# A change to a kernel

A Trainium2 kernel in Tile for eight cores. Each change is traced through the code before it is run; then its result is given, and at the end why.

## The inputs

From the reference program:

~~~python
D_MODEL = 1024
BATCH = 1
SEQ = 512
DEPTH = 2
CHUNK = 64
N_A_LAYERS = DEPTH // 2
N_B_LAYERS = DEPTH - N_A_LAYERS
POOL_WINDOWS = (2, 4, 8, 16)
N_POOL_GROUPS = len(POOL_WINDOWS)
POOL_GROUP_DIM = D_MODEL // N_POOL_GROUPS
HEAD_DIM = 64
N_HEADS = D_MODEL // HEAD_DIM
N_KV_HEADS = N_HEADS // 8
GROUP = N_HEADS // N_KV_HEADS
WINDOW = 128
WINDOW_CHUNKS = WINDOW // CHUNK
ROPE_THETA = 10000.0
N_EXPERTS = 32
TOP_K = 4
D_FF = D_MODEL // 4
EXPERT_BLOCK = 512
SWIGLU_LIMIT = 7.0
SWIGLU_ALPHA = 1.702
LN_EPS = 1e-5
DEEPNORM_ALPHA = (2.0 * DEPTH) ** 0.25
DEEPNORM_BETA = (8.0 * DEPTH) ** -0.25
kernel_name = "yoco_pool_swa_sink_moe_deepnorm_trunk"
_drawn_inputs = setup_float32
def setup_float32(seed: int = 0) -> dict:
    key = jax.random.key(0)
    ks = jax.random.split(key, 24)
    f32 = jnp.float32
    D = D_MODEL
    sd = D ** -0.5
    nrm = lambda k, shape, s: jax.random.normal(k, shape, f32) * s
    kv_dim = N_KV_HEADS * HEAD_DIM
    w_k = nrm(ks[10], (D, kv_dim), sd)
    w_v = nrm(ks[11], (D, kv_dim), sd * DEEPNORM_BETA)
    return {
        "x": nrm(ks[0], (BATCH, SEQ, D), 1.0),
        "c": nrm(ks[1], (BATCH, D), 1.0),
        "w_ada": nrm(ks[2], (DEPTH, D, 6 * D), sd),
        "b_ada": nrm(ks[3], (DEPTH, 6 * D), 0.01),
        "ln_g": 1.0 + nrm(ks[4], (DEPTH, 2, D), 0.05),
        "ln_b": nrm(ks[5], (DEPTH, 2, D), 0.01),
        "pool_w": nrm(ks[6], (N_A_LAYERS, N_POOL_GROUPS, POOL_GROUP_DIM, POOL_GROUP_DIM),
                       POOL_GROUP_DIM ** -0.5 * DEEPNORM_BETA),
        "pool_scale": 1.0 + nrm(ks[7], (N_A_LAYERS, D), 0.1),
        "w_kv_ada": nrm(ks[8], (D, 2 * D), sd),
        "b_kv_ada": nrm(ks[9], (2 * D,), 0.01),
        "w_kv": jnp.concatenate([w_k, w_v], axis=1),
        "w_q": nrm(ks[12], (N_B_LAYERS, D, N_HEADS * HEAD_DIM), sd),
        "w_o": nrm(ks[13], (N_B_LAYERS, N_HEADS * HEAD_DIM, D),
                    (N_HEADS * HEAD_DIM) ** -0.5 * DEEPNORM_BETA),
        "sinks": nrm(ks[14], (N_B_LAYERS, N_HEADS), 0.5),
        "w_router": nrm(ks[15], (DEPTH, D, N_EXPERTS), sd),
        "b_router": nrm(ks[16], (DEPTH, N_EXPERTS), 0.01),
        "w_up": nrm(ks[17], (DEPTH, N_EXPERTS, D, 2 * D_FF), sd),
        "b_up": nrm(ks[18], (DEPTH, N_EXPERTS, 2 * D_FF), 0.01),
        "w_down": nrm(ks[19], (DEPTH, N_EXPERTS, D_FF, D), D_FF ** -0.5 * DEEPNORM_BETA),
        "b_down": nrm(ks[20], (DEPTH, N_EXPERTS, D), 0.01),
    }
def setup_float32(seed=0):
    import zlib
    import numpy as np
    out = dict(_drawn_inputs(seed))
    spreads = {}
    factors = {'b_ada': 2.686,
     'b_kv_ada': 33.487,
     'sinks': 8.0,
     'b_router': 2.999,
     'b_up': 8.0,
     'b_down': 7.217}
    for name, (base, spread) in spreads.items():
        noise = np.random.default_rng([zlib.crc32(name.encode()), seed]).standard_normal(out[name].shape)
        drawn = base * np.exp(spread * noise) if base else spread * noise
        out[name] = __import__('jax').numpy.asarray(drawn.astype(out[name].dtype))
    for name, factor in factors.items():
        out[name] = (out[name] * factor).astype(out[name].dtype)
    return out
def setup_inputs():
    return {k: jnp.asarray(v).astype(jnp.bfloat16) for k, v in setup_float32(0).items()}
~~~

## The kernel

This version passes the check below. Parts that the changes do not touch are left out, as marked.

~~~python
from contextlib import ExitStack
import ml_dtypes
import numpy as np
import concourse.bass as bass
from concourse import mybir
BF = mybir.dt.bfloat16
F32 = mybir.dt.float32
U32 = mybir.dt.uint32
ALU = mybir.AluOpType
ACT = mybir.ActivationFunctionType
AX = mybir.AxisListType
G8 = [list(range(8))]
C8 = ("core_a", "core_b", "hbm")
ALPHA = 4.0 ** 0.25
EPS = 1e-5
WINS = (2, 4, 8, 16)
def input_shard_spec():
    return {
        "c": (None, C8),
        "w_ada": (None, C8, None),
        "w_kv_ada": (C8, None),
        "w_up": (None, C8, None, None),
        "b_up": (None, C8, None),
        "w_down": (None, C8, None, None),
    }
# ... lines 26 to 45 stand in the diff
    band = np.zeros((2, 128, 4, 2, 64), np.float32)
    for v in range(2):
        for g, w in enumerate(WINS):
            for t in range(64):
                cnt = min(t + 1, w) if v == 0 else w
                base = t if v == 0 else 16 + t
                for j in range(cnt):
                    band[v, base - j, g, 0, t] += 1.0 / cnt
                band[v, base, g, 0, t] -= 1.0
                band[v, base, g, 1, t] = 1.0
    pos = np.arange(512, dtype=np.float32)
    inv = (10000.0 ** (-np.arange(0, 64, 2, dtype=np.float32) / 64)).astype(np.float32)
    ang = pos[:, None] * inv[None, :]
    cos, sin = np.cos(ang), np.sin(ang)
    for r in range(8):
        out[r, :, 0:512] = band[min(r, 1)].reshape(128, 512)
        rope = np.zeros((128, 2, 64), np.float32)
# ... lines 63 to 67 left out
    mask = np.zeros((2, 128), np.float32)
    mask[:, :64] = -1e30
    out[0, :, 768:1024] = mask.reshape(-1)
    return out.view(np.float32)
def kernel(tc, ins, outs):
    nc = tc.nc
    out = outs[0]
    k_st = nc.inline_tensor(_static_pack(), name="k_st")
    k_core = nc.inline_tensor(_core_pack(), name="k_core")
    with ExitStack() as st:
        cp = st.enter_context(tc.tile_pool(name="const", bufs=1))
        wp = st.enter_context(tc.tile_pool(name="wts", bufs=1))
        sp = st.enter_context(tc.tile_pool(name="work", bufs=1))
        rp = st.enter_context(tc.tile_pool(name="rot", bufs=1))
        r2 = st.enter_context(tc.tile_pool(name="rot2", bufs=2))
        st.enter_context(tc.manual_schedule(engines={mybir.EngineType.SP, mybir.EngineType.Pool}))
        pp = st.enter_context(tc.tile_pool(name="psum", bufs=8, space=bass.MemoryType.PSUM))
        def ps(shape=(128, 512), dt=F32):
            return pp.tile(list(shape), dt, tag="ps", name="ps")
        def allgather(dst, src, pat, **sizes):
            with tc.collective(replica_groups=G8, shared_outs=[dst], sems=1) as cc:
                inc = cc.remote_dma_broadcast_einops(dst, src, remote_sem=cc.sems[0], repeat=pat, sizes=sizes or None)
                cc.wait_inc(cc.sems[0], inc, acquire=[dst])
        def pair(ends, how, pat, **sizes):
            with tc.collective(replica_groups=G8, shared_outs=[d for d, _ in ends], sems=2) as cc:
                incs = [cc.remote_dma_broadcast_einops(d, s_, remote_sem=cc.sems[i], sizes=sizes or None, **{how: pat}) for i, (d, s_) in enumerate(ends)]
                for i, (d, _) in enumerate(ends):
                    cc.wait_inc(cc.sems[i], incs[i], acquire=[d])
        def alltoall(dst, src, pat, **sizes):
            with tc.collective(replica_groups=G8, shared_outs=[dst], sems=1) as cc:
                inc = cc.remote_dma_broadcast_einops(dst, src, remote_sem=cc.sems[0], rearrange=pat, sizes=sizes or None)
                cc.wait_inc(cc.sems[0], inc, acquire=[dst])
        def load(dst, src, eng=None):
            (eng or nc.sync).dma_start(out=dst, in_=src)
        def gate(ap):
            load(gt[0:1, 0:8], ap)
        gt = cp.tile([1, 8], F32, name="gt")
        warm = cp.tile([128, 1], F32, name="warm")
        nc.vector.memset(warm[:], 0.0)
        nc.scalar.activation(warm[:], warm[:], ACT.Tanh)
        c_sb = cp.tile([128, 1], BF, name="c_sb")
        load(c_sb[:], ins["c"].rearrange("o p -> p o"))
        wada0 = wp.tile([128, 5120], BF, tag="wada", name="wada")
        load(wada0[:, 0:2048], ins["w_ada"][0, :, 1024:3072])
        vr1 = cp.tile([112, 128], BF, name="vr1")
        load(vr1[0:96, :], ins["b_ada"].rearrange("l (j f) -> (l j) f", f=128), nc.scalar)
        load(vr1[96:112, :], ins["b_kv_ada"].rearrange("(j f) -> j f", f=128), nc.scalar)
        vr2 = cp.tile([72, 128], BF, name="vr2")
        load(vr2[0:32, :], ins["ln_g"].rearrange("l i (j f) -> (l i j) f", f=128), nc.scalar)
        load(vr2[32:64, :], ins["ln_b"].rearrange("l i (j f) -> (l i j) f", f=128), nc.scalar)
        load(vr2[64:72, :], ins["pool_scale"].rearrange("l (j f) -> (l j) f", f=128), nc.scalar)
        Wg = sp.tile([128, 4, 2, 256], BF, tag="P", name="Wg")
        load(Wg[:], ins["pool_w"][0].rearrange("g (k p) d -> p g k d", p=128), nc.scalar)
        pid = nc.sync.partition_id()
        vpid = nc.vector.partition_id()
        is0 = nc.sync.snap(pid == 0)
        xpool = rp.tile([80, 1024], BF, tag="z", name="xpool")
        load(xpool[:], ins["x"][0, bass.ds(nc.s_assert_within(pid * 64 - 16 + is0 * 16, 0, 432), 80), :])
# ... lines 126 to 149 stand in the diff
        wkv = wp.tile([128, 8, 256], BF, name="wkv")
        wkvs = wp.tile([128, 8, 128], BF, name="wkvs")
        sinkt = cp.tile([128, 4, 2], BF, name="sinkt")
# ... lines 153 to 159 stand in the diff
            load_dn(0, range(4))
            load(bdn[:], ins["b_down"].rearrange("l e d -> e l d"))
# ... lines 162 to 168 stand in the diff
            for pr in range(2):
                load(sinkt[pr * 64:(pr + 1) * 64],
# ... lines 171 to 177 stand in the diff
        def loads3():
            load_up(1, (2, 3))
            load_dn(1, range(4))
# ... lines 181 to 189 stand in the diff
        nc.vector.memset(ones[:], 1.0)
        onesd = cp.tile([128, 128], F32, name="onesd")
        nc.vector.memset(onesd[:], 1.0 / 1024)
        onesr = cp.tile([1, 64], F32, name="onesr")
        nc.vector.memset(onesr[:], 1.0)
        onesb = cp.tile([128, 128], BF, name="onesb")
# ... lines 196 to 204 stand in the diff
        bd = cp.tile([128, 2, 2, 128], BF, name="bd")
# ... lines 206 to 211 stand in the diff
        nc.vector.tensor_mul(cf[:, 2:3], cf[:, 1:2], c_sb[:])
        chl = cp.tile([128, 2], BF, name="chl")
        nc.vector.tensor_copy(chl[:, 0:1], cf[:, 2:3])
        nc.vector.tensor_sub(chl[:, 1:2], cf[:, 2:3], chl[:, 0:1])
        adac = cp.tile([128, 112], F32, name="adac")
        def ada(ws, c0, nm):
            n = sum(w.shape[-1] for w in ws) // 128
            p = ps((128, n, 2))
            i = 0
            for w in ws:
                for j in range(w.shape[-1] // 128):
                    nc.tensor.matmul(p[:, i, :], lhsT=w[:, j * 128:(j + 1) * 128], rhs=chl[:], start=True, stop=True)
                    i += 1
            src = cp.tile([128, n], F32, name="adas" + nm)
            nc.vector.tensor_reduce(out=src[:], in_=p[:], op=ALU.add, axis=AX.X)
            allp = rp.tile([128, 8, n], F32, tag="zc" if nm == "C" else "adag" + nm, name="adag")
            allgather(allp[:], src[:], "R p f -> S p R f")
            return allp
        def ada_sum(allp, c0):
            n = allp.shape[2]
            nc.vector.tensor_reduce(out=adac[:, c0:c0 + n], in_=allp[:].rearrange("p r n -> p n r"), op=ALU.add, axis=AX.X)
# ... lines 233 to 237 left out
        def bc(col):
            return col.unsqueeze(2).to_broadcast([128, 8, 64])
        def v3(t):
            return t.rearrange("p (k t) -> p k t", k=8)
        def col(nm):
            return cp.tile([128, 8], F32, name=nm)
        gA = ada([wada0[:, 0:2048]], 8, "A")
        gate(gA[0:1, 0, 0:8])
        load(wada0[:, 2048:5120], ins["w_ada"][0, :, 3072:6144])
        load(wr[:], ins["w_router"].rearrange("l (k p) e -> p l k e", p=128))
        load(brt[:], ins["b_router"][:, :].unsqueeze(0))
        loads1()
        vcol = cp.tile([128, 184], F32, name="vcol")
        pvc = ps((128, 184), BF)
        nc.tensor.transpose(pvc[:, 0:112], vr1[:], ident[0:112, 0:112])
        nc.tensor.transpose(pvc[:, 112:184], vr2[:], ident[0:72, 0:72])
# ... lines 254 to 265 left out
        pT = cp.tile([128, 8, 64], BF, name="pT")
        ax = rp.tile([128, 8, 64], F32, tag="base", name="base")
        for b2 in range(2):
            pb = ps((128, 4, 128))
# ... lines 270 to 274 left out
            nc.vector.tensor_mul(pT[:, b2 * 4:b2 * 4 + 4, :], pb[:, :, 0:64], sc1p[:, b2 * 4:b2 * 4 + 4].unsqueeze(2).to_broadcast([128, 4, 64]))
        pm = ps((128, 8, 64))
# ... lines 277 to 282 left out
        wr32 = cp.tile([128, 2, 8, 32], F32, name="wr32")
        nc.scalar.copy(wr32[:], wr[:])
        br32 = cp.tile([1, 2, 32], F32, name="br32")
        nc.scalar.copy(br32[:], brt[:])
        def residual(pm, gate_col, ax):
            z = rp.tile([128, 8, 64], F32, tag="z", name="z")
            p, pr = [ps((64, 1)), ps((64, 1))], ps((128, 64))
            for hf in range(2):
                hs = slice(hf * 4, hf * 4 + 4)
                src = pm[hf][:] if isinstance(pm, list) else pm[:, hs, :]
                nc.vector.tensor_mul(z[:, hs, :], src, gate_col[:, hs].unsqueeze(2).to_broadcast([128, 4, 64]))
                nc.vector.tensor_add(z[:, hs, :], z[:, hs, :], ax[:, hs, :])
                stats(z, hf, p, pr)
            return z, p, pr
        def stats(z, hf, p, pr):
            zh = z[:, hf * 4:hf * 4 + 4, :]
            sq = r2.tile([128, 4, 64], F32, tag="sq", name="sq")
            nc.scalar.activation(sq[:], zh, ACT.Square)
            st = r2.tile([128, 2, 64], F32, tag="st", name="st")
            nc.vector.tensor_reduce(out=st[:, 0, :], in_=zh.rearrange("p k t -> p t k"), op=ALU.add, axis=AX.X)
            nc.vector.tensor_reduce(out=st[:, 1, :], in_=sq[:].rearrange("p k t -> p t k"), op=ALU.add, axis=AX.X)
            for c in range(2):
                nc.tensor.matmul(p[c][:], lhsT=st[:, c, :], rhs=onesd[:, 0:1], start=(hf == 0), stop=(hf == 1))
            nc.tensor.matmul(pr[:], lhsT=onesd[:], rhs=st[:, 0, :], start=(hf == 0), stop=(hf == 1))
        def layernorm(z, p, pr):
# ... lines 308 to 310 left out
            var = nc.vector.scalar_tensor_tensor(out=v[:, 3:4], in0=p[1][:], scalar=EPS, in1=v[:, 2:3], op0=ALU.add, op1=ALU.subtract)
# ... lines 312 to 314 left out
            with tc.issue_after(var.ins):
                nc.vector.tensor_sub(zc[:], z[:], pr[:].unsqueeze(1).to_broadcast([128, 8, 64]))
            dg = rp.tile([64, 64], F32, tag="dg", name="dg")
            nc.vector.tensor_scalar_mul(dg[:], ident[0:64, 0:64], rs[:])
            p3 = ps((128, 1, 64))
            nc.tensor.matmul(p3[:, 0, :], lhsT=onesf[:], rhs=dg[:], start=True, stop=True)
            xh = rp.tile([128, 8, 64], F32, tag="xh", name="xh")
            nc.vector.tensor_mul(xh[:], zc[:], p3[:].to_broadcast([128, 8, 64]))
            return xh
        def affine(dst, xh, A, B, split=0, rows=False):
            for k in range(8):
                o = dst[:, k % 4, k // 4, :] if rows else dst[:, k, :]
                if k < split:
                    nc.scalar.activation(o, xh[:, k, :], ACT.Identity, scale=A[:, k:k + 1], bias=B[:, k:k + 1])
                else:
                    nc.vector.tensor_scalar(out=o, in0=xh[:, k, :], scalar1=A[:, k:k + 1], scalar2=B[:, k:k + 1], op0=ALU.mult, op1=ALU.add)
        def AB(sh, sc, l, i, nm):
            A, B, s1 = col("A" + nm), col("B" + nm), col("S" + nm)
# ... lines 333 to 343 left out
        def router_weights(l, A, B):
            wra = rp.tile([128, 8, 32], F32, tag="wra", name="wra")
            nc.vector.tensor_mul(wra[:], wr32[:, l], A[:].unsqueeze(2).to_broadcast([128, 8, 32]))
            p = ps((1, 32))
# ... lines 348 to 352 left out
        def route(xh, wra, row):
            p = ps((64, 32))
# ... lines 355 to 367 left out
            nc.scalar.activation(e4[:], v8[:, 0:4], ACT.Exp, bias=nm[:], accum_out=sm[:, 0:1])
            i4 = rp.tile([64, 4], F32, tag="i4", name="i4")
            nc.vector.tensor_copy(i4[:], i8[:, 0:4])
            oh = rp.tile([64, 4, 32], F32, tag="oh", name="oh")
            nc.vector.tensor_tensor(out=oh[:], in0=iota32.unsqueeze(1).to_broadcast([64, 4, 32]),
                                    in1=i4[:].unsqueeze(2).to_broadcast([64, 4, 32]), op=ALU.is_equal)
            nc.vector.reciprocal(sm[:, 1:2], sm[:, 0:1])
            nc.vector.tensor_mul(oh[:], oh[:], e4[:].unsqueeze(2).to_broadcast([64, 4, 32]))
            G = rp.tile([64, 32], F32, tag="G", name="G")
            nc.vector.tensor_reduce(out=G[:], in_=oh[:].rearrange("t k e -> t e k"), op=ALU.add, axis=AX.X)
            Gb = rp.tile([64, 32], BF, tag="Gb", name="Gb")
# ... lines 379 to 486 stand in the diff
                    nc.vector.tensor_add(dst, dst, src)
                elif dt % 2:
                    nc.scalar.copy(dst, src)
                else:
                    nc.vector.tensor_copy(dst, src)
        def moe_layer(l, xh, A2, B2, G2, rw, hook=None):
            hb = rp.tile([128, 4, 2, 64], BF, tag="hb", name="hb")
            affine(hb, xh, A2, B2, 3, rows=True)
            Gb = route(xh, *rw)
            pt = ps((128, 4, 128), BF)
            for j in range(4):
                nc.tensor.transpose(pt[:, j, :], hb[:, j], ident)
            hr = rp.tile([128, 512], BF, tag="orow", name="orow")
            nc.scalar.copy(hr[:], pt[:].rearrange("p j d -> p (j d)"))
            hrow = sp.tile([128, 2, 4, 512], BF, tag="hrow", name="hrow")
            Ga = rp.tile([128, 4, 4], BF, tag="Ga", name="Ga")
            outs3 = [hrow[:, 0], hrow[:, 1], Ga[:]]
            with tc.collective(replica_groups=G8, shared_outs=outs3, sems=3) as cc:
                incs = [cc.remote_dma_broadcast_einops(hrow[:, b], hr[b * 64:(b + 1) * 64, :], remote_sem=cc.sems[b],
                                                       repeat="R (q p) f -> S (R p) q f", sizes={"q": 4}) for b in range(2)]
                incs.append(cc.remote_dma_broadcast_einops(Ga[:], Gb[:], remote_sem=cc.sems[2], rearrange="R (q p) (S e) -> S (R p) q e",
                                                           sizes={"q": 4, "e": 4}))
                for i in range(3):
                    cc.wait_inc(cc.sems[i], incs[i], acquire=[outs3[i]])
            if l == 0:
# ... lines 512 to 534 stand in the diff
                for k in range(4):
# ... lines 536 to 545 stand in the diff
        xh = layernorm(*residual(pm, g1s, ax))
        zpp = moe_layer(0, xh, A2, B2, adac[:, 40:48], rw, lambda i: ada_sum(ada(wada1, 48, "C"), 48) if i == 1 else None)
        A1, B1 = AB(adac[:, 48:56], adac[:, 56:64], 0, 1, "1b")
        Ak, Bk = AB(adac[:, 96:104], adac[:, 104:112], 0, 1, "kv")
        A2, B2 = AB(adac[:, 72:80], adac[:, 80:88], 1, 0, "2b")
        nc.gpsimd.tensor_copy(wkvs[:, :, 0:64], wkv[:, :, 64:128])
        nc.gpsimd.tensor_copy(wkvs[:, :, 64:128], wkv[:, :, 0:64])
        xh = layernorm(*zpp)
        hkv = rp.tile([128, 8, 64], BF, tag="hb", name="hb")
        affine(hkv, xh, Ak, Bk, 3)
# ... lines 556 to 558 left out
        pk = ps((128, 2, 64))
# ... lines 560 to 563 left out
        pv = ps((128, 128))
# ... lines 565 to 570 left out
        nc.scalar.copy(msg[:, 128:256], pv[:])
        prk = ps((128, 2, 64))
        nc.tensor.matmul(prk[:], lhsT=perm, rhs=kb[:], start=True, stop=True)
        cosb = ropet[:, 0, :].unsqueeze(1)
        sinb = ropet[:, 1, :].unsqueeze(1)
        kt1 = rp.tile([128, 2, 64], F32, tag="kt1", name="kt1")
        kt2 = rp.tile([128, 2, 64], F32, tag="kt2", name="kt2")
        nc.vector.tensor_mul(kt1[:], pk[:], cosb.to_broadcast([128, 2, 64]))
        nc.vector.tensor_mul(kt2[:], prk[:], sinb.to_broadcast([128, 2, 64]))
        nc.vector.tensor_add(msg[:, 0:128].rearrange("p (s t) -> p s t", s=2), kt1[:], kt2[:])
        kvall = sp.tile([128, 8, 256], BF, tag="hT", name="hT", bufs=2)
        allgather(kvall[:], msg[:], "R p f -> S p R f")
        gate(kvall[0:1, 0, 0:16].bitcast(F32))
        loads3()
        pq = ps((128, 8, 64))
        for j in range(8):
            for k in range(8):
                nc.tensor.matmul(pq[:, j, :], lhsT=wq[k // 4][:, k % 4, j * 128:(j + 1) * 128], rhs=h1[:, k, :], start=(k == 0), stop=(k == 7))
        qb = rp.tile([128, 8, 64], BF, tag="qb", name="qb")
# ... lines 590 to 597 stand in the diff
        nc.vector.tensor_add(qT[:], qt1[:], qt2[:])
        prev = nc.vector.snap((vpid + 7) % 8)
        kp = rp.tile([128, 256], BF, tag="kp", name="kp")
        nc.vector.tensor_copy(kp[:], kvall[:, bass.ds(prev, 1), :].rearrange("p o f -> p (o f)"))
        for kvh in range(2):
            for par in range(2):
                s = kvh ^ par
                rr = slice(par * 64, par * 64 + 64)
                nc.gpsimd.tensor_copy(bd[rr, kvh, par, 64:128], msg[rr, s * 64:(s + 1) * 64])
                nc.vector.tensor_copy(bd[rr, kvh, par, 0:64], kp[rr, s * 64:(s + 1) * 64])
# ... lines 608 to 615 left out
        for b2 in range(2):
            p = ps((128, 2, 256))
            for jj in range(2):
                nc.tensor.matmul(p[:, jj, :], lhsT=ident, rhs=masks, start=(jj == 0), stop=False)
# ... lines 620 to 623 left out
        for b2 in range(2):
            bs = slice(b2 * 4, b2 * 4 + 4)
            pj = psc[b2][:].rearrange("p j (u k) -> p (j u) k", u=2)
            nc.vector.reduce_max(mx[:, bs], pj, axis=AX.X)
            nc.vector.tensor_max(mx[:, bs], mx[:, bs], sinkf[:, bs])
            nmx = r2.tile([128, 4], F32, tag="nmx", name="nmx")
# ... lines 630 to 635 left out
        for b2 in range(2):
            ppt = ps((128, 4, 128), BF)
            for u in range(4):
                nc.tensor.transpose(ppt[:, u, :], P_[:, b2 * 4 + u, :], ident)
            PT = r2.tile([128, 4, 128], BF, tag="th", name="PT")
            nc.vector.tensor_copy(PT[:], ppt[:])
            PTs.append(PT)
        for b2 in range(2):
            bs = slice(b2 * 4, b2 * 4 + 4)
            po = ps((128, 4, 65))
            for u in range(4):
                nc.tensor.matmul(po[:, u, :], lhsT=PTs[b2][:, u, :], rhs=vaug[:, b2, :], start=True, stop=True)
            rs = r2.tile([128, 4], F32, tag="rs", name="rs")
            nc.vector.tensor_add(rs[:].unsqueeze(2), po[:, :, 64:65], sk[:, bs].unsqueeze(2))
            nc.vector.reciprocal(rs[:], rs[:])
            nc.vector.tensor_mul(O[:, bs, :], po[:, :, 0:64], rs[:].unsqueeze(2).to_broadcast([128, 4, 64]))
        pot = ps((128, 4, 128), BF)
        for jj in range(4):
            nc.tensor.transpose(pot[:, jj, :], O[:, 2 * jj:2 * jj + 2, :], ident)
        oT = rp.tile([128, 8, 64], BF, tag="h1", name="oT")
        nc.vector.tensor_copy(oT[:], pot[:].rearrange("d j (r t) -> d (j r) t", r=2))
        pm = ps((128, 8, 64))
# ... lines 658 to 664 left out
        o16 = rp.tile([128, 4, 2, 64], BF, tag="hb", name="hb")
        for k in range(8):
            if k % 4 == 0 or k == 1:
                nc.scalar.activation(o16[:, k % 4, k // 4, :], xh[:, k, :], ACT.Identity, scale=lng(1, 1)[:, k:k + 1], bias=lnb(1, 1)[:, k:k + 1])
                continue
            nc.vector.tensor_scalar(out=o16[:, k % 4, k // 4, :], in0=xh[:, k, :], scalar1=lng(1, 1)[:, k:k + 1], scalar2=lnb(1, 1)[:, k:k + 1],
                                    op0=ALU.mult, op1=ALU.add)
        pt = ps((128, 4, 128), BF)
        for j in range(4):
            nc.tensor.transpose(pt[:, j, :], o16[:, j], ident)
# ... lines 675 to 681 stand in the diff
~~~

## The check

Each version is built for the chip and then run in the instruction-level simulator with its race detector on. The run must end, and the outputs must be finite and agree with the reference within bounds. A version can fail by a data race, a semaphore race, a deadlock, NaN or inf, wrong values, a read of memory that it has not written, or a refusal by the build. The simulator fills memory that was never written with NaN and refuses most reads of bytes that still belong to an earlier tile. Tile gives a tile its slot at its first write; tiles of one tag take their slots in the order in which the code first writes them, while other ready work may be reordered; a deadlock over slots is found when the kernel is built. The race detector takes semaphore waits and drains, with what follows from them, as order. Queue order serves between TensorE's matmuls and transposes, except in the row-tile case below; on another engine it does not order a compute instruction's write after an earlier compute instruction's read, whatever the distance. It also counts as data races, when nothing orders them, two engines on one PSUM bank and 32-partition quadrant, reads included; two matmuls from different row tiles of one tiling mode into one bank and quadrant; and two Pool instructions in which different Q7 cores both read or both write the same 16 partitions, the cores being counted from each operand's start partition. A wait on an engine's compute instruction covers its earlier compute instructions. Most reads of SBUF or PSUM bytes last written under another tensor's name are refused, padding included.

## Change 1, to the kernel above

~~~diff
--- before.py
+++ after.py
@@ -26,20 +26,18 @@
 def _f32cols(a):
     return np.ascontiguousarray(a.astype(np.float32)).view(ml_dtypes.bfloat16)
 def _static_pack():
-    out = np.zeros((128, 2112), ml_dtypes.bfloat16)
+    out = np.zeros((128, 1216), ml_dtypes.bfloat16)
     out[:, 0:128] = np.eye(128)
     for m in range(128):
         out[m + 32 if m % 64 < 32 else m - 32, 128 + m] = 1.0
     out[:, 256:320] = _f32cols(np.tile(np.arange(32, dtype=np.float32), (128, 1)))
-    for e in range(4):
-        g, s = e // 2, e % 2
-        out[e, 320 + s * 512 + g * 256:320 + s * 512 + g * 256 + 256] = 1.0
-    out[:, 1344:1600] = np.arange(1, 257)
+    idx = np.arange(1, 385)
+    out[:, 320:704] = np.where(idx > 256, idx - 512, idx)
     low = np.triu(np.ones((128, 128)), 1)
-    out[:, 1600:1728] = low
-    out[:, 1728:1856] = -(low + np.eye(128))
-    out[:, 1856:1984] = 1.0
-    out[:, 1984:2112] = -1.0
+    out[:, 704:832] = low
+    out[:, 832:960] = -(low + np.eye(128))
+    out[:, 960:1088] = 1.0
+    out[:, 1088:1216] = -1.0
     return out.view(np.float32)
 def _core_pack():
     out = np.zeros((8, 128, 1024), ml_dtypes.bfloat16)
@@ -126,24 +124,25 @@
         kcf = cp.tile([128, 512], F32, name="kcf")
         kc = kcf[:].bitcast(BF)
         load(kcf[:], k_core[bass.ds(pid, 1), :, :].rearrange("o p f -> (o p) f"))
-        kstf = cp.tile([128, 1056], F32, name="kstf")
+        kstf = cp.tile([128, 608], F32, name="kstf")
         kst = kstf[:].bitcast(BF)
         load(kstf[:], k_st[:, :], nc.scalar)
         wr = cp.tile([128, 2, 8, 32], BF, name="wr")
         brt = cp.tile([1, 2, 32], BF, name="brt")
-        bupr = cp.tile([4, 2, 512], BF, name="bupr")
+        bupr = cp.tile([128, 2, 512], BF, name="bupr")
+        nc.gpsimd.memset(bupr[:], 0.0)
         wup, wdn = [], []
         for l in range(2):
             wup.append([])
             wdn.append([])
         def load_up(l, es):
             for e in es:
-                t = wp.tile([128, 8, 512], BF, tag="wup", name="wup", bufs=7)
+                t = wp.tile([128, 8, 512], BF, tag="wup", name="wup", bufs=6)
                 load(t[:], ins["w_up"][l, e].rearrange("(k p) f -> p k f", p=128))
                 wup[l].append(t)
         def load_dn(l, es):
             for e in es:
-                t = wp.tile([128, 2, 1024], BF, tag="wdn", name="wdn", bufs=6)
+                t = wp.tile([128, 2, 1024], BF, tag="wdn", name="wdn", bufs=4)
                 load(t[:], ins["w_down"][l, e].rearrange("(k p) f -> p k f", p=128))
                 wdn[l].append(t)
         bdn = cp.tile([32, 2, 1024], BF, name="bdn")
@@ -153,7 +152,7 @@
         wq, wo = [], []
         wada1 = []
         def loads1():
-            load(bupr[:], ins["b_up"].rearrange("l e f -> e l f"))
+            load(bupr[0:4], ins["b_up"].rearrange("l e f -> e l f"))
             load_up(0, (0,))
         def loads2():
             load_up(0, (1, 2, 3))
@@ -162,7 +161,7 @@
             t = wp.tile([128, 5120], BF, tag="wada", name="wada")
             load(t[:, 0:3072], ins["w_ada"][1, :, 0:3072])
             load(t[:, 3072:5120], ins["w_kv_ada"][:, :])
-            t2 = wp.tile([128, 4096], BF, tag="wup", name="wup", bufs=7)
+            t2 = wp.tile([128, 4096], BF, tag="wup", name="wup", bufs=6)
             load(t2[:, 0:3072], ins["w_ada"][1, :, 3072:6144])
             wada1.extend([t[:, 0:3072], t2[:, 0:3072], t[:, 3072:5120]])
             load(wkv[:], ins["w_kv"].rearrange("(k p) n -> p k n", p=128))
@@ -171,7 +170,7 @@
                      ins["sinks"][0].rearrange("(j r u) -> j r u", r=2, u=2)[:, pr, :].unsqueeze(0).to_broadcast([64, 4, 2]))
             for lst, nm in ((wq, "w_q"), (wo, "w_o")):
                 for hf in range(2):
-                    w_ = wp.tile([128, 4, 1024], BF, tag="wup", name="wup", bufs=7)
+                    w_ = wp.tile([128, 4, 1024], BF, tag="wup", name="wup", bufs=6)
                     load(w_[:], ins[nm][0, hf * 512:(hf + 1) * 512, :].rearrange("(k p) n -> p k n", p=128))
                     lst.append(w_)
             load_up(1, (0, 1))
@@ -181,9 +180,8 @@
         ident = kst[:, 0:128]
         perm = kst[:, 128:256]
         iota32 = kst[0:64, 256:320].bitcast(F32)
-        onehot = kst[0:4, 320:1344].rearrange("k (s c) -> k s c", s=2)
-        iota = kst[:, 1344:1600]
-        prefix = kst[:, 1600:2112].rearrange("p (a m) -> p a m", a=4)
+        iota = kst[:, 320:704]
+        prefix = kst[:, 704:1216].rearrange("p (a m) -> p a m", a=4)
         ropet = kc[:, 512:768].bitcast(F32).rearrange("p (a t) -> p a t", a=2)
         masks = kc[:, 768:1024]
         ones = cp.tile([32, 128], BF, name="ones")
@@ -196,9 +194,9 @@
         nc.vector.memset(onesb[:], 1.0 / 1024)
         onesf = cp.tile([64, 128], F32, name="onesf")
         nc.vector.memset(onesf[:], 1.0)
-        one8 = cp.tile([128, 8], F32, name="one8")
-        nc.vector.memset(one8[:], 1.0)
-        Wt = cp.tile([128, 12], BF, name="Wt")
+        one16 = cp.tile([128, 16], F32, name="one16")
+        nc.vector.memset(one16[:], 1.0)
+        Wt = cp.tile([128, 20], BF, name="Wt")
         nc.vector.memset(Wt[:], 0.0)
         nhalf = cp.tile([64, 1], F32, name="nhalf")
         nc.vector.memset(nhalf[:], -0.5)
@@ -206,6 +204,8 @@
         nc.gpsimd.memset(bd[:], 0.0)
         vaug = cp.tile([128, 2, 65], BF, name="vaug")
         nc.gpsimd.memset(vaug[:, :, 64:65], 1.0)
+        for _ in range(8):
+            nc.vector.memset(ps()[:], 0.0)
         cf = cp.tile([128, 4], F32, name="cf")
         nc.scalar.activation(cf[:, 0:1], c_sb[:], ACT.Tanh, scale=0.5)
         nc.vector.tensor_scalar(out=cf[:, 1:2], in0=cf[:, 0:1], scalar1=0.5, scalar2=0.5, op0=ALU.mult, op1=ALU.add)
@@ -379,108 +379,134 @@
             nc.vector.tensor_scalar_mul(Gb[:], G[:], sm[:, 1:2])
             return Gb
         PE = mybir.EngineType.PE
-        shapes = [bass.ShapeRegisterHandle(PE, g) for g in range(2)]
+        shapes = [bass.ShapeRegisterHandle(PE, i) for i in range(8)]
         def positions(Ga):
-            m = rp.tile([128, 2, 4], F32, tag="m", name="m")
-            gv = Ga[:].rearrange("p q (g s) -> p g q s", s=2)
-            nc.vector.tensor_add(m[:], gv[:, :, :, 0], gv[:, :, :, 1])
-            nc.vector.tensor_scalar(out=m[:], in0=m[:], scalar1=0.0, scalar2=None, op0=ALU.is_gt)
-            nc.vector.tensor_tensor_scan(out=Wt[:, 4:12], data0=one8[:], data1=m[:].rearrange("p g q -> p (g q)"), initial=0.0,
+            m = rp.tile([128, 4, 4], F32, tag="m", name="m")
+            nc.vector.tensor_scalar(out=m[:], in0=Ga[:].rearrange("p q e -> p e q"), scalar1=0.0, scalar2=None, op0=ALU.is_gt)
+            nc.vector.tensor_tensor_scan(out=Wt[:, 4:20], data0=one16[:], data1=m[:].rearrange("p e q -> p (e q)"), initial=0.0,
                                          op0=ALU.mult, op1=ALU.add)
-            W = Wt[:].rearrange("p (g q) -> p g q", q=4)
-            p = ps((128, 2, 2))
+            W = Wt[:].rearrange("p (e q) -> p e q", q=4)
+            p = ps((128, 2, 4))
             for i in range(4):
-                nc.tensor.matmul(p[:, i // 2, :], lhsT=prefix[:, i, :], rhs=W[:, 1 - i % 2:3 - i % 2, 3], start=(i == 0), stop=(i == 3))
-            pos = rp.tile([128, 2, 4], F32, tag="pos", name="pos")
-            nc.vector.tensor_add(pos[:], W[:, 1:3, :], p[:, 0, :].unsqueeze(2).to_broadcast([128, 2, 4]))
+                nc.tensor.matmul(p[:, i // 2, :], lhsT=prefix[:, i, :], rhs=W[:, 1 - i % 2:5 - i % 2, 3], start=(i == 0), stop=(i == 3))
+            cnt = rp.tile([128, 4], F32, tag="cnt", name="cnt")
+            nc.vector.tensor_scalar_max(cnt[:], p[:, 1, :], 1.0)
+            tot = rp.tile([128, 2], F32, tag="tot", name="tot")
+            nc.vector.tensor_reduce(out=tot[:], in_=cnt[:].rearrange("p (g s) -> p g s", s=2), op=ALU.add, axis=AX.X)
+            big = rp.tile([128, 1], F32, tag="big", name="big")
+            nc.vector.tensor_max(big[:], tot[:, 0:1], tot[:, 1:2])
+            lim = rp.tile([128, 1], F32, tag="lim", name="lim")
+            nc.vector.tensor_scalar(out=lim[:], in0=big[:], scalar1=384.0, scalar2=-320.0, op0=ALU.is_gt, op1=ALU.mult)
+            nc.vector.tensor_scalar_add(lim[:], lim[:], 512.0)
+            pos = rp.tile([128, 4, 4], F32, tag="pos", name="pos")
+            nc.vector.tensor_add(pos[:], W[:, 1:5, :], p[:, 0, :].unsqueeze(2).to_broadcast([128, 4, 4]))
             nc.vector.tensor_mul(pos[:], pos[:], m[:])
-            return pos, p
-        def expert_round(l, r, hrow, Gh, pos, cnt, YT, hook=None):
+            return pos, cnt, lim, big
+        def dyn(ap, e):
+            return (ap[:, ::-1] if e % 2 else ap).shape_from_register(shapes[e])
+        def expert_round(l, r, hrow, dg, pos, cnt, lim, YT, hook=None):
+            slot = rp.tile([128, 4, 4], F32, tag="slot", name="slot")
+            cf_ = rp.tile([1, 4], F32, tag="cf_", name="cf_")
+            ci = rp.tile([1, 4], mybir.dt.int32, tag="ci", name="ci")
             if r:
-                posr = rp.tile([128, 2, 4], F32, tag="posr", name="posr")
-                nc.vector.tensor_scalar_add(posr[:], pos[:], -256.0 * r)
-                pos = posr
-            P = sp.tile([128, 4, 2, 256], BF, tag="P", name="P")
-            for q in range(4):
-                for g in range(2):
-                    nc.vector.tensor_scalar(out=P[:, q, g, :], in0=iota, scalar1=pos[:, g, q:q + 1], scalar2=None, op0=ALU.is_equal)
-            ci = rp.tile([1, 2], mybir.dt.int32, tag="ci", name="ci")
-            cf_ = rp.tile([1, 2], F32, tag="cf_", name="cf_")
-            nc.vector.tensor_scalar(out=cf_[:], in0=cnt, scalar1=-256.0 * r, scalar2=256.0, op0=ALU.add, op1=ALU.min)
-            nc.vector.tensor_scalar_max(ci[:], cf_[:], 1.0)
-            hT = sp.tile([128, 8, 512], BF, tag="hT", name="hT", bufs=2)
-            for b in range(2):
-                pd = [ps() for _ in range(4)]
-                for j in range(4):
+                nc.vector.tensor_scalar(out=cf_[:], in0=cnt[0:1, :], scalar1=-192.0 * r, scalar2=192.0, op0=ALU.add, op1=ALU.min)
+                nc.vector.tensor_scalar_max(ci[:], cf_[:], 1.0)
+                posr = rp.tile([128, 4, 4], F32, tag="posr", name="posr")
+                nc.vector.tensor_scalar_add(posr[:], pos[:], -192.0 * r)
+                nc.vector.scalar_tensor_tensor(out=posr[:], in0=posr[:], scalar=0.0, in1=posr[:], op0=ALU.is_gt, op1=ALU.mult)
+                nc.vector.scalar_tensor_tensor(out=slot[:], in0=posr[:], scalar=192.0, in1=posr[:], op0=ALU.is_le, op1=ALU.mult)
+            else:
+                nc.vector.tensor_scalar(out=ci[:], in0=cnt[0:1, :], scalar1=lim[0:1, :], scalar2=None, op0=ALU.min)
+                nc.vector.scalar_tensor_tensor(out=slot[:], in0=pos[:], scalar=lim[:], in1=pos[:], op0=ALU.is_le, op1=ALU.mult)
+            odd = slot[:].rearrange("p (g s) q -> p g s q", s=2)[:, :, 1, :]
+            nc.vector.tensor_scalar(out=odd, in0=odd, scalar1=-1.0, scalar2=385.0, op0=ALU.mult, op1=ALU.add)
+            wrap = rp.tile([128, 4, 4], F32, tag="wrap", name="wrap")
+            nc.vector.tensor_scalar(out=wrap[:], in0=slot[:], scalar1=256.0, scalar2=-512.0, op0=ALU.is_gt, op1=ALU.mult)
+            nc.vector.tensor_add(slot[:], slot[:], wrap[:])
+            n = [nc.tensor.value_load(ci[0:1, e:e + 1], min_val=1, max_val=383) for e in range(4)]
+            nc.tensor.move_shape(shapes[0:4], [[(-1 if e % 2 else 1, n[e])] for e in range(4)])
+            nc.tensor.move_shape(shapes[4:8], [[(0, n[e])] for e in range(4)])
+            P = sp.tile([128, 4, 4, 384], BF, tag="P", name="P")
+            for e in range(4):
+                for q in range(4):
+                    nc.vector.tensor_scalar(out=P[:, e, q, :], in0=iota, scalar1=slot[:, e, q:q + 1], scalar2=None, op0=ALU.is_equal)
+            hT = sp.tile([128, 8, 2, 384], BF, tag="hT", name="hT", bufs=2)
+            for g in range(2):
+                for dt in range(8):
+                    pd = ps((128, 384))
+                    for e in (2 * g, 2 * g + 1):
+                        for q in range(4):
+                            nc.tensor.matmul(dyn(pd[:], e), lhsT=hrow[:, dt // 4, q, (dt % 4) * 128:(dt % 4) * 128 + 128], rhs=dyn(P[:, e, q, :], e),
+                                             start=(q == 0), stop=(q == 3))
+                    if dt % 2 and g:
+                        nc.vector.tensor_copy(hT[:, dt, g, :], pd[:])
+                    else:
+                        nc.scalar.copy(hT[:, dt, g, :], pd[:])
+            a = sp.tile([128, 2, 2, 384], BF, tag="a", name="a")
+            PT = sp.tile([128, 6, 512], BF, tag="PT_", name="PT_")
+            yT = sp.tile([128, 8, 2, 384], BF, tag="hT", name="hT", bufs=2)
+            y = sp.tile([128, 6, 1024], BF, tag="hT", name="hT", bufs=2)
+            bv = bupr[:, l, :].rearrange("e (j m g) -> e j m g", j=2, g=2)
+            def up(g, j):
+                pu = [ps((128, 384)), ps((128, 384))]
+                for gi in range(2):
+                    for e in (2 * g, 2 * g + 1):
+                        wv = wup[l][e][:].rearrange("p k (j m g) -> p k j m g", j=2, g=2)
+                        nc.tensor.matmul(dyn(pu[gi][:], e), lhsT=bv[:, j, :, gi], rhs=ident[:, e:e + 1].to_broadcast([128, 384]).shape_from_register(shapes[4 + e]),
+                                         start=True, stop=False)
+                        for k in range(8):
+                            nc.tensor.matmul(dyn(pu[gi][:], e), lhsT=wv[:, k, j, :, gi], rhs=dyn(hT[:, k, g, :], e), start=False, stop=(k == 7))
+                g_ = r2.tile([128, 384], F32, tag="gq", name="gq")
+                nc.vector.tensor_scalar_min(g_[:], pu[0][:], 7.0)
+                th = r2.tile([128, 384], BF, tag="th", name="th")
+                nc.scalar.activation(th[:], g_[:], ACT.Tanh, scale=0.851)
+                li = r2.tile([128, 384], F32, tag="li", name="li")
+                nc.vector.tensor_scalar(out=li[:], in0=pu[1][:], scalar1=7.0, scalar2=-7.0, op0=ALU.min, op1=ALU.max)
+                nc.vector.scalar_tensor_tensor(out=li[:], in0=li[:], scalar=1.0, in1=g_[:], op0=ALU.add, op1=ALU.mult)
+                nc.vector.scalar_tensor_tensor(out=a[:, j, g, :], in0=th[:], scalar=1.0, in1=li[:], op0=ALU.add, op1=ALU.mult)
+            def scatter(g):
+                for c in range(3):
+                    p = ps()
                     for q in range(4):
-                        nc.tensor.matmul(pd[j][:], lhsT=hrow[:, b, q, j * 128:(j + 1) * 128], rhs=P[:, q], start=(q == 0), stop=(q == 3))
-                    if j % 2:
-                        nc.vector.tensor_copy(hT[:, b * 4 + j, :], pd[j][:])
+                        for e in (2 * g, 2 * g + 1):
+                            nc.tensor.matmul(p[:, q * 128:q * 128 + 128], lhsT=P[:, e, q, c * 128:c * 128 + 128], rhs=dg[:, e, q, :],
+                                             start=(e % 2 == 0), stop=(e % 2 == 1))
+                    nc.scalar.copy(PT[:, g * 3 + c, :], p[:])
+            def down(g):
+                for dt in range(8):
+                    py = ps((128, 384))
+                    for e in (2 * g, 2 * g + 1):
+                        for j in range(2):
+                            nc.tensor.matmul(dyn(py[:], e), lhsT=wdn[l][e][:, j, dt * 128:dt * 128 + 128], rhs=dyn(a[:, j, g, :], e),
+                                             start=(j == 0), stop=(j == 1))
+                    if dt % 2:
+                        nc.vector.tensor_copy(yT[:, dt, g, :], py[:])
                     else:
-                        nc.scalar.copy(hT[:, b * 4 + j, :], pd[j][:])
-            n = [nc.tensor.value_load(ci[0:1, g:g + 1], min_val=1, max_val=256) for g in range(2)]
-            nc.tensor.move_shape(shapes, [[(1, n[0])], [(1, n[1])]])
-            a = sp.tile([128, 2, 2, 512], BF, tag="a", name="a")
-            PT = sp.tile([128, 4, 4, 128], BF, tag="PT_", name="PT_")
-            def gate_rows(s):
-                pg = ps()
-                for g in range(2):
-                    for q in range(4):
-                        nc.tensor.matmul(pg[:, g * 256:g * 256 + 256], lhsT=Gh[:, q, 2 * g + s:2 * g + s + 1].to_broadcast([128, 128]), rhs=P[:, q, g, :],
-                                         start=(g == 0 and q == 0), stop=(g == 1 and q == 3))
-                gr = r2.tile([128, 512], BF, tag="gr", name="gr")
-                nc.scalar.copy(gr[:], pg[:])
-                return gr
-            def transposed(h):
-                pt = ps((128, 2, 4, 128), BF)
-                for i in range(2):
-                    for q in range(4):
-                        nc.tensor.transpose(pt[:, i, q, :], P[:, q, h, i * 128:(i + 1) * 128], ident)
-                nc.scalar.copy(PT[:, 2 * h:2 * h + 2], pt[:])
-            for s in range(2):
-                gr = None
-                for j in range(2):
-                    pu = [ps(), ps()]
-                    for gi in range(2):
-                        bv = bupr[:, l, :].rearrange("e (j m g) -> e j m g", j=2, g=2)
-                        nc.tensor.matmul(pu[gi][:], lhsT=bv[:, j, :, gi], rhs=onehot[:, s, :], start=True, stop=False)
-                    for gi in range(2):
-                        for g in range(2):
-                            wv = wup[l][2 * g + s][:].rearrange("p k (j m g) -> p k j m g", j=2, g=2)
-                            for k in range(8):
-                                cs = slice(g * 256, g * 256 + 256)
-                                nc.tensor.matmul(pu[gi][:, cs].shape_from_register(shapes[g]), lhsT=wv[:, k, j, :, gi],
-                                                 rhs=hT[:, k, cs].shape_from_register(shapes[g]), start=False, stop=(g == 1 and k == 7))
-                    if gr is None:
-                        gr = gate_rows(s)
-                    g_ = r2.tile([128, 512], F32, tag="gq", name="gq")
-                    nc.vector.tensor_scalar_min(g_[:], pu[0][:], 7.0)
-                    th = r2.tile([128, 512], BF, tag="th", name="th")
-                    nc.scalar.activation(th[:], g_[:], ACT.Tanh, scale=0.851)
-                    li = r2.tile([128, 512], F32, tag="li", name="li")
-                    nc.vector.tensor_scalar(out=li[:], in0=pu[1][:], scalar1=7.0, scalar2=-7.0, op0=ALU.min, op1=ALU.max)
-                    nc.vector.scalar_tensor_tensor(out=li[:], in0=li[:], scalar=1.0, in1=gr[:], op0=ALU.add, op1=ALU.mult)
-                    nc.vector.scalar_tensor_tensor(out=g_[:], in0=th[:], scalar=1.0, in1=g_[:], op0=ALU.add, op1=ALU.mult)
-                    nc.vector.tensor_mul(a[:, s, j, :], g_[:], li[:])
-                transposed(s)
-                if hook:
-                    hook(s)
-            y = sp.tile([128, 4, 1024], BF, tag="hT", name="hT", bufs=2)
-            for i in range(4):
-                for h in range(2):
-                    py = ps()
-                    for s in range(2):
-                        for j in range(2):
-                            nc.tensor.matmul(py[:], lhsT=a[:, s, j, i * 128:(i + 1) * 128], rhs=wdn[l][2 * (i // 2) + s][:, j, h * 512:(h + 1) * 512],
-                                             start=(s == 0 and j == 0), stop=(s == 1 and j == 1))
-                    if h:
-                        nc.vector.tensor_copy(y[:, i, h * 512:(h + 1) * 512], py[:])
+                        nc.scalar.copy(yT[:, dt, g, :], py[:])
+                for c in range(3):
+                    pt = ps((128, 1024), BF)
+                    for dt in range(8):
+                        nc.tensor.transpose(pt[:, dt * 128:dt * 128 + 128], yT[:, dt, g, c * 128:c * 128 + 128], ident)
+                    if c % 2:
+                        nc.scalar.copy(y[:, g * 3 + c, :], pt[:])
                     else:
-                        nc.scalar.copy(y[:, i, h * 512:(h + 1) * 512], py[:])
+                        nc.vector.tensor_copy(y[:, g * 3 + c, :], pt[:])
+            for j in range(2):
+                up(0, j)
+            if hook:
+                hook(0)
+            for j in range(2):
+                up(1, j)
+            scatter(0)
+            down(0)
+            scatter(1)
+            if hook:
+                hook(1)
+            down(1)
             for dt in range(8):
                 po = ps()
-                for i in range(4):
-                    nc.tensor.matmul(po[:], lhsT=y[:, i, dt * 128:(dt + 1) * 128], rhs=PT[:, i], start=(i == 0), stop=(i == 3))
+                for i in range(6):
+                    nc.tensor.matmul(po[:], lhsT=y[:, i, dt * 128:(dt + 1) * 128], rhs=PT[:, i], start=(i == 0), stop=(i == 5))
                 dst = YT[:, dt // 4, :, dt % 4, :].rearrange("p r (q x) -> p q r x", q=4)
                 src = po[:].rearrange("p (q r x) -> p q r x", q=4, r=8)
                 if r:
@@ -512,23 +538,27 @@
                 gate(Ga[0:1, 0:4, :].rearrange("p q e -> p (q e)").bitcast(F32))
                 loads2()
             base = resid(xh, l, 0)
-            pos, pc = positions(Ga)
-            Gh = rp.tile([128, 4, 4], BF, tag="Gh", name="Gh")
+            pos, cnt, lim, big = positions(Ga)
+            Gh = rp.tile([128, 4, 4], F32, tag="Gh", name="Gh")
             nc.scalar.mul(Gh[:], Ga[:], 0.5)
-            cnt = rp.tile([1, 4], F32, tag="cnt", name="cnt")
-            nc.vector.tensor_copy(cnt[:, 0:2], pc[0:1, 1, :])
+            dg = sp.tile([128, 4, 4, 128], BF, tag="dg", name="dg")
+            for e in range(4):
+                for q in range(4):
+                    nc.gpsimd.tensor_scalar_mul(dg[:, e, q, :], ident, Gh[:, q, e:e + 1])
             ri = rp.tile([1, 1], mybir.dt.int32, tag="ri", name="ri")
-            nc.vector.tensor_max(ri[:], cnt[:, 0:1], cnt[:, 1:2])
             YT = sp.tile([128, 2, 8, 4, 64], BF, tag="YT", name="YT")
-            expert_round(l, 0, hrow, Gh, pos, cnt[:, 0:2], YT, hook)
-            many = nc.values_load(ri[0:1, 0:1], engines=[PE, mybir.EngineType.DVE, mybir.EngineType.Activation], min_val=0, max_val=512)
-            with tc.If(many > 256):
-                expert_round(l, 1, hrow, Gh, pos, cnt[:, 0:2], YT)
+            expert_round(l, 0, hrow, dg, pos, cnt, lim, YT, hook)
+            nc.vector.tensor_copy(ri[:], big[0:1, :])
+            many = nc.values_load(ri[0:1, 0:1], engines=[PE, mybir.EngineType.DVE, mybir.EngineType.Activation], min_val=0, max_val=1024)
+            with tc.If(many > 384):
+                for r in (1, 2):
+                    expert_round(l, r, hrow, dg, pos, cnt, lim, YT)
             pg = ps((32, 64), BF)
             nc.tensor.transpose(pg[:], Gb[:], ident[0:64, 0:64])
             GT = rp.tile([32, 64], BF, tag="GT", name="GT")
             nc.vector.tensor_copy(GT[:], pg[:])
-            got = [sp.tile([128, 8, 4, 64], BF, tag="got", name="got", bufs=2) for _ in range(2)]
+            got2 = sp.tile([128, 2, 8, 4, 64], BF, tag="P", name="got")
+            got = [got2[:, hf] for hf in range(2)]
             pf = []
             for hf in range(2):
                 t = ps((128, 4, 64))
@@ -536,10 +566,10 @@
                     dt = hf * 4 + k
                     nc.tensor.matmul(t[:, k, :], lhsT=bdn[:, l, dt * 128:(dt + 1) * 128], rhs=GT[:], start=(k == 0), stop=False)
                 pf.append(t)
-            pair([(g[:], YT[:, hf]) for hf, g in enumerate(got)], "rearrange", "R p S k t -> S p R k t")
+            pair([(g, YT[:, hf]) for hf, g in enumerate(got)], "rearrange", "R p S k t -> S p R k t")
             for hf in range(2):
                 for r in range(8):
-                    nc.tensor.matmul(pf[hf][:], lhsT=ident, rhs=got[hf][:, r], start=False, stop=(r == 7))
+                    nc.tensor.matmul(pf[hf][:], lhsT=ident, rhs=got2[:, hf, r], start=False, stop=(r == 7))
             return residual(pf, G2, base)
         A2, B2 = AB(adac[:, 24:32], adac[:, 32:40], 0, 0, "2a")
         rw = router_weights(0, A2, B2)
@@ -590,8 +620,8 @@
         nc.scalar.mul(qb[:], pq[:], 0.125)
         prq = ps((128, 8, 64))
         nc.tensor.matmul(prq[:], lhsT=perm, rhs=qb[:], start=True, stop=True)
-        qt1 = r2.tile([128, 8, 64], F32, tag="gq", name="gq")
-        qt2 = r2.tile([128, 8, 64], F32, tag="li", name="li")
+        qt1 = r2.tile([128, 8, 64], F32, tag="qr", name="qr")
+        qt2 = r2.tile([128, 8, 64], F32, tag="qr", name="qr")
         nc.vector.tensor_mul(qt1[:], qb[:], cosb.to_broadcast([128, 8, 64]))
         nc.vector.tensor_mul(qt2[:], prq[:], sinb.to_broadcast([128, 8, 64]))
         qT = rp.tile([128, 8, 64], BF, tag="qT", name="qT")
@@ -675,7 +705,7 @@
         orow = rp.tile([128, 512], BF, tag="orow", name="orow")
         nc.vector.tensor_copy(orow[:], pt[:].rearrange("p j d -> p (j d)"))
         ov = out[0].rearrange("(p q) (b f) -> b p q f", q=4, b=2)
-        fin = [sp.tile([128, 4, 512], BF, tag="got", name="got", bufs=2) for _ in range(2)]
-        pair([(fin[b][:], orow[b * 64:(b + 1) * 64, :]) for b in range(2)], "repeat", "R (p q) f -> S (R p) q f", q=4)
+        fin = sp.tile([128, 2, 4, 512], BF, tag="P", name="fin")
+        pair([(fin[:, b], orow[b * 64:(b + 1) * 64, :]) for b in range(2)], "repeat", "R (p q) f -> S (R p) q f", q=4)
         for b in range(2):
-            (nc.sync if b else nc.scalar).dma_start(out=ov[b], in_=fin[b][:])
+            (nc.sync if b else nc.scalar).dma_start(out=ov[b], in_=fin[:, b])
~~~

### Trace

1. The hunks in order.
- `_static_pack`: 2112 columns become 1216; `onehot` goes, `iota` has 384 entries, `prefix` moves to 704.
- `kstf` is 608 wide. `bupr` has 128 partitions, zeroed by Pool, and `load(bupr[0:4], ...)` fills four.
- Tag `wup` has 6 slots, `wdn` 4.
- `one16`, `Wt` (20 wide), and eight `nc.vector.memset(ps()[:], 0.0)`.
- `positions` works per expert and returns `cnt, lim, big`. `expert_round` is rewritten: 384 columns per expert pair, the odd expert reversed, eight shape registers.
- `moe_layer`: `dg` on Pool, up to two extra rounds under `If`, `got2` on tag `P`.
- Query rotation uses tag `qr`; `fin` moves to tag `P`.

2. Static pack. 320+384=704, then four blocks of 128 end at 1216; 1216 bf16 are 608 fp32. `prefix` is `kst[:, 704:1216]`, four blocks. `idx > 256` becomes `idx - 512`, so 257..384 map to -255..-128, all integers exact in bf16.

3. Does the slot arithmetic match `iota`? Even expert: position 0 stays 0, unmatched; position 300 becomes -212, which is index 300. Odd expert: `-1*slot + 385` sends position 1 to 384, then -128, the last column; an unselected token gives 385, then -127, absent from the table. The numbering is sound.

4. Prefix sums. `W[:, 1 - i % 2:5 - i % 2, 3]` takes W rows 1..4 for even i and 0..3 for odd i, all within 20/4=5 rows. `start=(i == 0)` clears the bank once, i=2 finds its bits clear and overwrites, which is the PSUM rule of the Trainium skill. The per-expert difference of cumulative sums is right. `tot` adds counts raised to at least 1, so with `big` at most 384 each count is at most 383, matching `max_val=383`; otherwise `lim` is 512-320=192.

5. Extra rounds. With `big` over 384, rounds of 192 per expert cover 192, 384 and 576, and 512 tokens fit in three. `r in (1, 2)` accumulates into `YT`. The `ri` bound of 1024 holds.

6. Weight slots. Six `wup` slots: four experts of layer 0, `t2`, the first `w_q` half; the second half waits in the SP queue for a release. All layer 0 weights, `t` and `t2` are earlier in that queue, so the experts run and free slots. In `loads3`, experts 2 and 3 wait for the `wq` halves, which the `pq` matmuls free with no need of those loads. `wdn` of layer 1 waits for layer 0's four, used up by then. No cycle appears.

7. Tag `hT`: three tiles in a round, two slots. First writes are `hT`, `yT`, `y`. `y` needs the slot of `hT`, whose last read is in `up(1, 1)`, before `down(0)`. The next round's `hT` needs `yT` freed by `down(1)`. It closes. Tag `P`: `got2` (8 KiB) follows `P` (12 KiB) after `scatter(1)`.

8. Space. `P` +8 KiB, `hT` +8, `dg` +4, `PT_` +2, `qr` +4; `wup` -8, `wdn` -8, `got` -8, `gr`, `gq`, `li` and `kstf` shrink too. The total falls.

9. Bias operand. `lhsT=bv[...]` now has K=128, with `ident[:, e:e+1]` selecting partition e. Partitions 4..127 are zero from `nc.gpsimd.memset(bupr[:], 0.0)`, and the load to the same tile follows it through tracked dependencies. Every byte has a writer.

10. Pool's new work: `dg[:, e, q, :]` from `ident` and fp32 `Gh`, all in SBUF at start partition 0, so each core keeps to its own partitions. Legal.

11. Accumulation groups in a pair's bank. In the gather, expert 0 does q=0..3, then expert 1 starts and clears the bank's bits. Expert 0 is finished and data survive a clear. In `up`, each expert runs bias and eight k before the next starts. `down` likewise. `scatter` starts at each q and finishes both experts before the next q. No partial sum is lost.

12. Which columns of `pd` are written? `dyn(pd[:], e)` writes `n[e]` columns: the even expert from 0 upward, the odd from 383 downward. 512 tokens with 4 of 32 experts give about 64 per expert, so typically columns 0..63 and 320..383. About 256 middle columns get no write from this tile. The reader is `nc.scalar.copy(hT[:, dt, g, :], pd[:])`, or `nc.vector.tensor_copy` for odd `dt` at g=1, all 384 columns.

13. Does anything else write the gap under this tile? `first_mm` clears bits, not data, so it writes nothing there. The removed code had no gap: `pd[j][:]` was written over 512 columns, and `pu[gi][:]` got a full-width bias matmul through `onehot` before the register-shaped ones. Now the bias too is register-shaped, its output by `shapes[e]` and its `ident` operand by `shapes[4 + e]`.

14. Does `nc.vector.memset(ps()[:], 0.0)` close it? It writes eight separate tiles, one per bank, before `ada`. It makes the bytes finite, so NaN is not expected, and gap rows meet zero columns of `PT`, so values would survive. But ownership is different: `pd` is a new tile made by a new `ps((128, 384))` call, and the gap bytes were last written by the memset tile or by later tiles such as the transposes'. The check refuses most reads of bytes that still belong to an earlier tile.

15. The same gap recurs in `nc.vector.tensor_scalar_min(g_[:], pu[0][:], 7.0)` and in the `py` copies to `yT`. The first met is `pd` at g=0, dt=0 of layer 0, unless the two counts sum to exactly 384.

16. Weighing. Numbering, slots, groups and space hold up. The one fault found is the full-width read of partly written PSUM tiles, certain on any schedule for these counts. The doubt is whether the simulator credits a register-shaped write with its static 384-column extent; the printed lines do not say. The forecast is a refused read at the first gather evacuation.

Verdict before the run: it reads memory that it has not written, or goes out of bounds (chance of passing: 33 in 100).

### Result

The version read memory that it had not written, or went out of bounds.

~~~text
concourse.bass_interp.WorkerFailure: Worker process crashed during simulation: 1 (exit code 1), 2 (exit code 1), 3 (exit code 1), 4 (exit code 1), 5 (exit code 1), 6 (exit code 1), 7 (exit code 1), 8 (exit code 1)
Worker 1 raised RuntimeError: Attempt to read data for psum tensor ps_612 (id: 23) accessed memory that's potentially conflicting with
- ps_208 (line 84, id: 7)
(The other workers' errors are in this exception's `raised`, and on stderr.)
~~~

## Trying a fix

Steps 12 to 15 found it. The read of ps_612 is a full-width evacuation of a partly written tile; its gap bytes still belong to ps_208 (line 84, id 7). Each `pd`, `pu` and `py` tile needs its own full-width write before the register-shaped ones.

~~~diff
--- before.py
+++ after.py
@@ -435,4 +435,5 @@
                 for dt in range(8):
                     pd = ps((128, 384))
+                    nc.vector.memset(pd[:], 0.0)
                     for e in (2 * g, 2 * g + 1):
                         for q in range(4):
@@ -450,4 +451,6 @@
             def up(g, j):
                 pu = [ps((128, 384)), ps((128, 384))]
+                for t in pu:
+                    nc.vector.memset(t[:], 0.0)
                 for gi in range(2):
                     for e in (2 * g, 2 * g + 1):
@@ -476,4 +479,5 @@
                 for dt in range(8):
                     py = ps((128, 384))
+                    nc.vector.memset(py[:], 0.0)
                     for e in (2 * g, 2 * g + 1):
                         for j in range(2):
~~~

All 384 columns now get a write under their own tile's name, and the gap holds zero. Each expert's `start=True` matmul still overwrites its own columns. Tile orders Vector's write before TensorE's, and Vector already takes part in the `If`. One step needs at most two such tiles together, out of eight slots, with no new space. The risk is a fault hidden behind this one, in the `wup` queue, tag `P` reuse or the register-shaped operands. Chance of passing: 77 in 100.

The patched version passed the check.

The run confirms that a full-width Vector write under each `pd`, `pu` and `py` tile cures the fault; the patched version was not run on a chip. It gives up zeroing once: a round now makes 16+8+16=40 such writes, and TensorE waits for each. The eight `nc.vector.memset(ps()[:], 0.0)` at the start now serve no read and could go. No run tested the three edits singly.

## Why change 1 failed

The rule comes from the check: most reads of bytes that still belong to an earlier tile are refused. A memset through another `ps()` call gives a new tile nothing, even in the same bank. Before the change, the full-width gather and down matmuls and the full-width `onehot` bias wrote every column that was read.

A chip would likely be unharmed (not run): the Trainium skill's PSUM page says that bytes a matmul does not write keep their old data. The next matmuls read only `n[e]` columns of `hT` and `a`, and in the last product gap rows of `y` meet zero rows of `PT`. Finite leftovers therefore vanish.

The trace in hindsight. Steps 12 to 14 decided it: the register-shaped writes, the full-width read, and memsets that belong to other tiles. Step 14, "gap rows meet zero columns of `PT`", is false: slots lie on the partitions of `PT`, so its gap rows are zero. Step 15, "unless the two counts sum to exactly 384", is false too: with `lim` at 192, counts of 200 and 200 also fill 192+192=384 columns. The result settles the doubt of step 16: the written extent follows the register, not the static 384 columns. Step 6 rested partly on left-out lines. The second and third places of step 15, `pu` and `py`, are covered in the patched version by their own memsets.

To carry over. When matmul outputs become register-shaped, compare the columns written at the real counts with the columns the evacuation reads. A memset made through another tile of the same tag does not initialise the tile that is read.
